# A change to a kernel

A Trainium2 kernel in Tile. Each change is traced through the code before it is run; then its result is given, and at the end why.

## The inputs

From the reference program:

~~~python
D_MODEL = 1024
BATCH = 1
SEQ = 1024
DEPTH = 1
CHUNK = 64
N_PREV_CHUNKS = 8
BAND_CHUNKS = N_PREV_CHUNKS + 1
N_HEADS = 16
HEAD_DIM = 64
D_ATTN = N_HEADS * HEAD_DIM
D_CONV = D_MODEL
CONV_WIDTH = 3
MAX_REL = 256
D_FF = 4 * D_MODEL
N_BRANCHES = 2
EPS = 1e-6
NEG_INF = -1e30
kernel_name = "chunk_causal_hybrid_attn_shortconv_block"
_drawn_inputs = setup_inputs
def setup_inputs(seed: int = 0) -> dict:
    key = jax.random.key(seed)
    ks = jax.random.split(key, 20)
    f32 = jnp.float32
    d_in = 3 * D_ATTN + 3 * D_CONV
    return {
        "x": jax.random.normal(ks[0], (BATCH, SEQ, D_MODEL), f32),
        "norm1_g": 1.0 + 0.05 * jax.random.normal(ks[1], (D_MODEL,), f32),
        "w_in": jax.random.normal(ks[2], (D_MODEL, d_in), f32) * D_MODEL ** -0.5,
        "q_norm_g": 1.0 + 0.05 * jax.random.normal(ks[3], (HEAD_DIM,), f32),
        "k_norm_g": 1.0 + 0.05 * jax.random.normal(ks[4], (HEAD_DIM,), f32),
        "rel_bias": 0.5 * jax.random.normal(ks[5], (N_HEADS, 2 * MAX_REL + 1), f32),
        "conv_w": jax.random.normal(ks[6], (CONV_WIDTH, D_CONV), f32) * CONV_WIDTH ** -0.5,
        "conv_b": 0.02 * jax.random.normal(ks[7], (D_CONV,), f32),
        "w_attn_proj": jax.random.normal(ks[8], (D_ATTN, D_MODEL), f32) * D_ATTN ** -0.5,
        "w_conv_proj": jax.random.normal(ks[9], (D_CONV, D_MODEL), f32) * D_CONV ** -0.5,
        "w_gate": jax.random.normal(ks[10], (D_MODEL, N_BRANCHES * D_MODEL), f32) * D_MODEL ** -0.5,
        "b_gate": 0.02 * jax.random.normal(ks[11], (N_BRANCHES * D_MODEL,), f32),
        "w_out": jax.random.normal(ks[12], (D_MODEL, D_MODEL), f32) * D_MODEL ** -0.5,
        "norm2_g": 1.0 + 0.05 * jax.random.normal(ks[13], (D_MODEL,), f32),
        "w_up": jax.random.normal(ks[14], (D_MODEL, D_FF), f32) * D_MODEL ** -0.5,
        "w_down": jax.random.normal(ks[15], (D_FF, D_MODEL), f32) * D_FF ** -0.5,
    }
def setup_inputs(seed=0):
    import zlib
    import numpy as np
    out = dict(_drawn_inputs(seed))
    spreads = {}
    factors = {'q_norm_g': 8.0, 'k_norm_g': 8.0, 'conv_b': 5.523, 'b_gate': 8.0}
    for name, (base, spread) in spreads.items():
        noise = np.random.default_rng([zlib.crc32(name.encode()), seed]).standard_normal(out[name].shape)
        drawn = base * np.exp(spread * noise) if base else spread * noise
        out[name] = __import__('jax').numpy.asarray(drawn.astype(out[name].dtype))
    for name, factor in factors.items():
        out[name] = (out[name] * factor).astype(out[name].dtype)
    return out
~~~

## The kernel

This version passes the check below. Parts that the changes do not touch are left out, as marked.

~~~python
from contextlib import ExitStack
import concourse.bass as bass
import concourse.tile as tile
from concourse import mybir
from concourse._compat import with_exitstack
from concourse.masks import make_identity
F32 = mybir.dt.float32
F32R = mybir.dt.float32r
AF = mybir.ActivationFunctionType
ALU = mybir.AluOpType
AX = mybir.AxisListType
PSUM = bass.MemoryType.PSUM
DRAM = bass.MemoryType.DRAM
P = 128
S = 1024
D = 1024
NH = 16
DH = 64
FF = 4096
NT = S // P
ND = D // P
HC = 512
EPS = 1e-6
NEG = -1e30
C_BG = 0
C_CW = 16
C_CB = 40
C_GQ = 48
C_GK = 49
C_G1 = 50
C_G2 = 58
NSV = 66
@with_exitstack
def block_kernel(ctx, tc, x, xt, wqkv, wcnv, wgate, wcp, wap, wout, wup, wdown,
# ... lines 35 to 43 stand in the diff
    make_identity(nc, ident)
    ones = const.tile([P, P], F32, name="ones")
    nc.gpsimd.memset(ones[:], 1.0)
    nhalf = const.tile([P, 4], F32, name="nhalf")
    nc.gpsimd.memset(nhalf[:], -0.5)
    gq8 = const.tile([P, 1], F32, name="gq8")
    nc.vector.tensor_scalar(gq8[:], sv[:, C_GQ:C_GQ + 1], DH ** -0.5, None, op0=ALU.mult)
    last = [None]
    def pin(ins):
        if last[0] is not None:
# ... lines 54 to 61 stand in the diff
        return (nc.scalar.copy(hi, src),
                nc.vector.tensor_tensor(lo, src, hi.bitcast(F32), op=ALU.subtract))
    def gate(ins):
        tc.add_manual_dep(ins.ins, last[0].ins.name, mybir.DependencyInfo(
            mybir.DependencyClass.NoSync, mybir.DependencyReason.DATA), reason="order")
        return ins
    def fetch_w(src, shape, name, pool=None):
        raw = (pool or wp[0]).tile([P] + shape, F32, name=f"r_{name}", tag="raw",
                                   bufs=2 if pool else wp[2])
        nc.sync.dma_start(raw[:], src)
        return raw
    def split_w(raw, name, gated=False):
        w = wp[0].tile([P, 2] + list(raw.shape[1:]), F32R, name=f"w_{name}", tag="w", bufs=wp[1])
        ins = split(w[:, 0], w[:, 1], raw[:])
        if gated:
            for i in ins:
                gate(i)
        return w
    def load_w(src, shape, name):
        return split_w(fetch_w(src, shape, name), name)
    def load_t(src, name):
        return [load_w(src[u], [4, P], f"{name}_{u}") for u in range(2)]
    def rstd(y, t, v):
        nc.gpsimd.tensor_tensor(y, v, nhalf[:, :v.shape[1]], op=ALU.pow)
# ... lines 86 to 92 stand in the diff
        return pool.tile([P, HC], F32, name=name, tag=tag)
    def t_stages(src, mov, evac, name, order=None):
        st = {}
        def load():
            st["w"] = load_t(src, name)
        def mm(c, kt):
# ... lines 99 to 123 stand in the diff
    attp = ExitStack()
# ... lines 125 to 134 stand in the diff
        for i in range(parts):
            nc.sync.dma_start(xg[:, i * n:(i + 1) * n], xt[st, :, i * n:(i + 1) * n])
        return xg
    def row_cut(xg, st, parts=1, gated=False):
        so = (st % 4) * P
        h = hT[st // 4]
        n = ND // parts
        for i in range(parts):
            k = slice(i * n, (i + 1) * n)
            g = sv[:, C_G1 + i * n:C_G1 + (i + 1) * n].unsqueeze(2).to_broadcast([P, n, P])
            ins = (nc.vector.tensor_tensor(xg[:, k], xg[:, k], g, op=ALU.mult),)
            ins += split(h[:, 0, k, so:so + P], h[:, 1, k, so:so + P], xg[:, k])
# ... lines 147 to 149 left out
    def row_scale(pool, sts):
        n, a = len(sts), sts[0]
        w = pool.tile([P, 4, 4], F32, name=f"rw{a}", tag="rw")
        ss, v, y, t = (w[:, i, :n] for i in range(4))
        for st in sts:
            xn = pool.tile([P, D], F32, name=f"xn{st}", tag="xn")
            nc.sync.dma_start(xn[:], x[st * P:(st + 1) * P, :])
            nc.scalar.activation(xn[:], xn[:], AF.Square, accum_out=w[:, 0, st - a:st - a + 1])
        nc.gpsimd.tensor_scalar(v, ss, 1.0 / D, EPS, op0=ALU.mult, op1=ALU.add)
        nc.gpsimd.tensor_scalar(rr[:, 1, a:a + n], v, EPS, None, op0=ALU.mult)
        rstd(y, t, v)
        nc.gpsimd.tensor_scalar(t, t, -0.5, 1.5, op0=ALU.mult, op1=ALU.add)
        nc.gpsimd.tensor_tensor(rr[:, 0, a:a + n], y, t, op=ALU.mult)
    PA = [slice(0, DH), slice(DH, P)]
    class Pair:
        pass
    def qkv_stages(p):
        c = Pair()
        c.qq, c.k2, c.qn = [None] * 2, [None] * 2, [None] * 2
        c.raw, c.ws = [None] * 4, [None] * 4
        def fetch(u, pool=None):
            c.raw[u] = fetch_w(wqkv[p, u], [2, 384], f"q{p}_{u}", pool)
        def cut(u, gated=True):
            c.ws[u] = split_w(c.raw[u], f"q{p}_{u}", gated)
        def mm(st, dt):
            hf, s4 = st // 4, st % 4
            def go():
                if st == 0 and dt == 0:
                    c.vt = a1.tile([P, NT, 2, 2, DH], F32R, name=f"vt{p}", tag="vt")
                if s4 == 0 and dt == 0:
                    c.qn[hf] = a1.tile([P, 4, 2, P], F32, name=f"qn{p}_{hf}", tag="qn")
                if dt == 0:
                    c.ps = bank(f"psq{p}_{st}")
                def mms(kt, ps, first, end):
                    for i, j in ps:
                        matmul(c.ps[:, :384], hT[hf][:, i, kt, s4 * P:(s4 + 1) * P],
                               c.ws[kt // 2][:, j, kt % 2, :], first and (i, j) == (0, 0),
                               end and (i, j) == (1, 0))
                if p == 0 and st == 0:
                    mms(dt, ((0, 0), (0, 1)), dt == 0, False)
                    if dt == ND - 1:
                        for kt in range(ND):
                            mms(kt, ((1, 0),), False, kt == ND - 1)
                else:
                    mms(dt, ((0, 0), (0, 1), (1, 0)), dt == 0, dt == ND - 1)
                if dt == ND - 1:
                    evac(st, c.ps)
            return go
        def evac(st, ps):
            hf, s4 = st // 4, st % 4
            qk = ps[:, 0:256].rearrange("p (a b) -> p a b", a=4)
            sq = a1.tile([P, 4, DH], F32, name=f"sq{p}_{st}", tag="sq")
            w = a1.tile([P, 4, 4], F32, name=f"qw{p}_{st}", tag="qw")
            ss, v, y, t = (w[:, i, :] for i in range(4))
            nc.scalar.square(sq[:], qk)
            nc.vector.tensor_reduce(ss, sq[:], axis=AX.X, op=ALU.add)
# ... lines 206 to 222 left out
        def tr_q(hf):
            def go():
                tq = pst.tile([P, HC], F32, name=f"tq{p}_{hf}", tag="tp")
                for s4 in range(4):
                    transpose(tq[:, s4 * P:(s4 + 1) * P], c.qn[hf][:, s4, 0, :])
                hl = a1.tile([P, 2, HC], F32R, name=f"qh{p}_{hf}", tag="qh", bufs=1)
                nc.scalar.activation(hl[:, 0], tq[:], AF.Copy, scale=gq8[:])
                nc.vector.scalar_tensor_tensor(hl[:, 1], tq[:], gq8[:], hl[:, 0].bitcast(F32),
                                               op0=ALU.mult, op1=ALU.subtract)
                c.qq[hf] = [a1.tile([P, 2, HC], F32R, name=f"q{t}{p}_{hf}", tag=f"q{t}")
                            for t in range(2)]
                for t in range(2):
                    for h in range(2):
                        for o in range(2):
                            nc.sync.dma_start(c.qq[hf][t][PA[o], h, :].bitcast(F32),
                                              hl[PA[h], t].bitcast(F32))
            return go
        def tr_k(hf):
            def go():
                tk = pst.tile([P, HC], F32, name=f"tk{p}_{hf}", tag="tp")
                for s4 in range(4):
                    transpose(tk[:, s4 * P:(s4 + 1) * P], c.qn[hf][:, s4, 1, :])
                kh = a1.tile([P, 2, HC], F32R, name=f"kh{p}_{hf}", tag="kh", bufs=1)
                gk = sv[:, C_GK:C_GK + 1]
                nc.scalar.activation(kh[:, 0], tk[:], AF.Copy, scale=gk)
                nc.vector.scalar_tensor_tensor(kh[:, 1], tk[:], gk, kh[:, 0].bitcast(F32),
                                               op0=ALU.mult, op1=ALU.subtract)
                k2 = c.k2[hf] = a1.tile([P, 2, HC], F32R, name=f"k2{p}_{hf}", tag="k2", bufs=3)
                for h in range(2):
                    for t in range(2):
                        nc.sync.dma_start(k2[PA[t], h, :].bitcast(F32), kh[PA[h], t].bitcast(F32))
            return go
        tiles = [[mm(st, dt) for dt in range(ND)] for st in range(NT)]
        return c, fetch, cut, tiles, [[tr_q(hf), tr_k(hf)] for hf in range(2)]
# ... lines 257 to 262 left out
        bt = biast[p, h] = a2.tile([P, 5 * P], F32, name=f"b{p}_{h}", tag="bias")
# ... lines 264 to 266 left out
    def unit_stages(p, c, m, h):
        lo = slice(h * DH, h * DH + DH)
        pr = {}
        def scores(b):
# ... lines 271 to 274 left out
            def go():
                sc = pss.tile([P, 2 * HC], F32, name=f"s{p}_{h}_{i}", tag="s")
                for f in range(2):
                    a, e = max(k0, f * HC), min(k1, (f + 1) * HC)
                    if a < e:
                        o = f * HC
# ... lines 281 to 283 left out
                pt = a2.tile([P, 5 * P], F32, name=f"p{p}_{h}_{i}", tag="pr", bufs=4)
                sm = a2.tile([P, 3], F32, name=f"sm{p}_{h}_{i}", tag="sm", bufs=4)
                pw = pt[:, :w]
                nc.vector.tensor_tensor_reduce(pw, sc[:, k0:k1], biast[p, h][:, 5 * P - w:], -1.0,
                                               3e38, ALU.add, ALU.min, sm[:, 0:1])
                nc.scalar.activation(pw, pw, AF.Exp, bias=sm[:, 0:1], scale=-1.0,
                                     accum_out=sm[:, 1:2])
                nc.vector.reciprocal(sm[:, 2:3], sm[:, 1:2])
                nc.vector.tensor_scalar(pw, pw, sm[:, 2:3], None, op0=ALU.mult)
                pr[b] = (pt, k0)
                if i == NT - 1:
                    load_bias(p + 1, h)
            return go
        j0 = max(0, 2 * m - 4)
        items = [(j, (0, 1)) for j in range(max(0, 2 * m - 3), 2 * m + 1)]
        if 2 * m - 4 >= 0:
            items.append((2 * m - 4, (0,)))
        items.append((2 * m + 1, (1,)))
        groups, n = [[]], 0
        for it in items:
            if n + len(it[1]) > 4:
                groups.append([])
                n = 0
            groups[-1].append(it)
            n += len(it[1])
        st = {"n": 0}
        def tr(g):
            def go():
                tp = pst.tile([P, HC], F32, name=f"tp{p}_{h}_{m}_{g}", tag="tp")
                n = 0
                for j, bs in groups[g]:
                    for b in bs:
                        src, k0 = pr[b]
                        transpose(tp[:, n * P:(n + 1) * P], src[:, j * P - k0:(j + 1) * P - k0])
                        n += 1
                pt = st[g] = a2.tile([P, 2, HC], F32R, name=f"pt{p}_{h}_{m}_{g}", tag="pt", bufs=3)
                split(pt[:, 0, :n * P], pt[:, 1, :n * P], tp[:, :n * P])
            return go
        def pv(g):
            def go():
                if g == 0:
                    st["av"] = psv.tile([P, 2 * P], F32, name=f"av{p}_{h}_{m}", tag="av")
# ... lines 326 to 331 left out
                               st["n"] == 0, st["n"] == 2 * len(items) - 1)
                        st["n"] += 1
                    n += len(bs)
                if g == len(groups) - 1:
                    if m % 2 == 0 and h == 0:
                        c.ao = a2.tile([P, 4 * P], F32, name=f"ao{p}_{m}", tag="ao")
                    tm = a2.tile([DH, 2 * P], F32, name=f"tm{p}_{h}_{m}", tag="tm", bufs=1)
                    nc.scalar.copy(tm[:], av[DH:P, :])
# ... lines 340 to 346 stand in the diff
        vs = [pv(g) for g in range(k)] + [skip] * (3 - k)
        return [scores(0), scores(1)], ts, vs
    now = [0]
    due = {}
    def later(n, f):
        due.setdefault(now[0] + n, []).append(f)
    def step():
# ... lines 354 to 356 left out
    def weave(main, fill):
        done = 0
        for n, f in enumerate(main):
# ... lines 360 to 365 left out
    def plan_weights(fetch, cut):
        for n, u, f in ((18, 0, fetch), (18, 1, fetch), (24, 0, cut), (32, 1, cut),
                        (38, 2, fetch), (38, 3, fetch), (60, 2, cut), (62, 3, cut)):
            later(n, lambda f=f, u=u: f(u))
    QN, VN = [7], [7]
    pairs = [qkv_stages(p) for p in range(NH // 2)]
    cur, fetch, cut, tiles, trs = pairs[0]
    with tc.tile_pool(name="ln1", bufs=2) as ln1:
        xs = {0: row_load(ln1, 0, 2)}
        for u in range(4):
            fetch(u, ln1 if u < 2 else None)
# ... lines 377 to 385 left out
        plan_weights(*pairs[1][1:3])
        banks = [(psmm, "mm")] * 2 + [(pst, "tp")] * 3 + [(psmm, "mm")] * 2 + [(psv, "av")]
        for st in range(NT):
            for n, f in enumerate(tiles[st]):
                f()
                if n == 0:
                    if st + 4 < NT:
                        xs[st + 4] = row_load(ln1, st + 4)
                    if st in (1, 3, 5):
                        row_scale(ln1, list(range(st + 2, min(st + 4, NT))))
                if n == 1 and st + 2 < NT:
# ... lines 397 to 403 left out
        banks = [(psmm, "mm")] * 2
    dg = [None]
    def diag(st):
        def go():
            if st == 0:
                dg[0] = a1.tile([P, NT, P], F32, name="dg", tag="qh", bufs=1)
            gate(nc.vector.tensor_scalar(dg[0][:, st, :], ident[:], rr[:, 0, st:st + 1], None,
                                         op0=ALU.mult))
        return go
    def spread_rows(c):
        def go():
            ps = pst.tile([P, HC], F32, name=f"rb{c}", tag="tp")
            for s4 in range(4):
                matmul(ps[:, s4 * P:(s4 + 1) * P], ones[:], dg[0][:, 4 * c + s4, :], True, True)
            nc.scalar.copy(rb[:, c * HC:(c + 1) * HC], ps[:])
        return go
    att2 = ExitStack()
# ... lines 421 to 432 stand in the diff
    NG = 5
    for p in range(NH // 2):
        nxt = None
        if p + 1 < NH // 2:
            nxt, fetch, cut, tiles, ntrs = pairs[p + 1]
            if p + 2 < NH // 2:
                plan_weights(*pairs[p + 2][1:3])
            fl = sum(tiles, [])
            fill = (fl[:10] + trs[1][:1] + fl[10:14] + trs[1][1:] + fl[14:42] + ntrs[0][:1]
                    + fl[42:46] + ntrs[0][1:] + fl[46:])
            if p == 0:
                for st in range(NT):
# ... lines 445 to 447 left out
        else:
            gs = sum([gate_stages(t) for t in range(NG)], [])
# ... lines 450 to 452 left out
        for m in range(4):
            for h in range(2):
                u = unit_stages(p, cur, m, h)
                if prev is not None:
                    t, v = prev[1], prev[2]
                    main += [u[0][0], t[0], t[1], u[0][1], t[2], v[0], v[1], v[2]]
                else:
                    main += [u[0][0], skip, skip, u[0][1]] + [skip] * 4
                prev = u
        if nxt is None:
            t, v = prev[1], prev[2]
            main += [t[0], t[1], v[0], t[2], v[1], v[2]]
        weave(main, fill)
# ... lines 466 to 612 stand in the diff
    c = np.ascontiguousarray
# ... lines 614 to 624 stand in the diff
    sv = np.concatenate([
        g["b_gate"].reshape(16, P).T,
        g["conv_w"].reshape(24, P).T,
        g["conv_b"].reshape(8, P).T,
        np.tile(g["q_norm_g"], 2)[:, None],
        np.tile(g["k_norm_g"], 2)[:, None],
# ... lines 631 to 639 stand in the diff
    import concourse.bacc as _bacc
    from concourse.bass_utils import run_bass_kernel_spmd as _run
    nc = _bacc.Bacc("TRN2", target_bir_lowering=False, num_devices=1)
    arrays, args = {}, []
    for name, a in _layout(inputs).items():
        arrays[f"in_{name}_dram"] = a
        args.append(nc.dram_tensor(f"in_{name}_dram", a.shape, mybir.dt.from_np(a.dtype),
                                   kind="ExternalInput").ap())
    args.append(nc.dram_tensor("out_0_dram", (D, S), F32, kind="ExternalOutput").ap())
# ... lines 649 to 651 left out
    import numpy as np
    return np.ascontiguousarray(r.results[0]["out_0_dram"].T)[None]
~~~

## The check

Each version is built for the chip and then run in the instruction-level simulator with its race detector on. The run must end, and the outputs must be finite and agree with the reference within bounds. A version can fail by a data race, a semaphore race, a deadlock, NaN or inf, wrong values, a read of memory that it has not written, or a refusal by the build. The simulator fills memory that was never written with NaN and refuses most reads of bytes that still belong to an earlier tile. Tile gives a tile its slot at its first write; tiles of one tag take their slots in the order in which the code first writes them, while other ready work may be reordered; a deadlock over slots is found when the kernel is built.

## Change 1, to the kernel above

~~~diff
--- before.py
+++ after.py
@@ -35,9 +35,7 @@
                  biasw, svec, out):
     nc = tc.nc
     const = ctx.enter_context(tc.tile_pool(name="const", bufs=1))
-    apool = ctx.enter_context(tc.tile_pool(name="apool", bufs=2))
     dram = ctx.enter_context(tc.tile_pool(name="dram", bufs=1, space=DRAM))
-    psmm = ctx.enter_context(tc.tile_pool(name="psmm", bufs=2, space=PSUM))
     sv = const.tile([P, NSV], F32, name="sv")
     nc.scalar.dma_start(sv[:], svec)
     ident = const.tile([P, P], F32, name="ident")
@@ -54,8 +52,8 @@
             tc.add_manual_dep(ins.ins, last[0].ins.name, mybir.DependencyInfo(
                 mybir.DependencyClass.NoSync, mybir.DependencyReason.DATA), reason="order")
         last[0] = ins
-    def matmul(ps, lhsT, rhs, start, stop):
-        pin(nc.tensor.matmul(ps, lhsT, rhs, start=start, stop=stop))
+    def matmul(ps, lhsT, rhs, start, stop, chain=False):
+        pin(nc.tensor.matmul(ps, lhsT, rhs, start=start, stop=stop, skip_group_check=chain))
     def transpose(o, i):
         pin(nc.tensor.transpose(o, i, ident[:]))
     def split(hi, lo, src):
@@ -86,7 +84,6 @@
         nc.gpsimd.tensor_tensor(t, y, y, op=ALU.mult)
         nc.gpsimd.tensor_tensor(t, t, v, op=ALU.mult)
     turn = [0]
-    banks = [(psmm, "mm")] * 2
     def bank(name):
         pool, tag = banks[turn[0] % len(banks)]
         turn[0] += 1
@@ -99,25 +96,22 @@
             def go():
                 if kt == 0:
                     st[c] = bank(f"ps_{name}_{c}")
-                w = st["w"][kt // 4]
+                w = st["w"][kt % 2]
                 for n, (i, j) in enumerate(((0, 0), (1, 0), (0, 1))):
-                    matmul(st[c][:], w[:, i, kt % 4, :], mov[c][:, j, kt, :],
+                    matmul(st[c][:], w[:, i, kt // 2, :], mov[c][:, j, kt, :],
                            kt == 0 and n == 0, kt == ND - 1 and n == 2)
                 if kt == ND - 1:
                     evac(c, st[c])
             return go
         return load, [[mm(c, kt) for kt in range(ND)] for c in range(2)]
-    def t_layout(*a):
-        load, halves = t_stages(*a)
-        load()
-        for h in halves:
-            for f in h:
-                f()
-    def new_act(name):
-        return [apool.tile([P, 2, ND, HC], F32R, name=f"{name}{c}", tag="act") for c in range(2)]
-    hT = new_act("hT")
+    hpool = ExitStack()
+    apool = hpool.enter_context(tc.tile_pool(name="apool", bufs=2))
+    hT = [apool.tile([P, 2, ND, HC], F32R, name=f"hT{c}", tag="act") for c in range(2)]
     rr = const.tile([P, 2, NT], F32, name="rr")
     rb = const.tile([P, S], F32, name="rb")
+    psm = ExitStack()
+    psmm = psm.enter_context(tc.tile_pool(name="psmm", bufs=2, space=PSUM))
+    banks = [(psmm, "mm")] * 2
     att = ExitStack()
     a1 = att.enter_context(tc.tile_pool(name="a1", bufs=2))
     wp = (a1, 6, 2)
@@ -125,10 +119,14 @@
     pst = attp.enter_context(tc.tile_pool(name="pst", bufs=3, space=PSUM))
     pss = attp.enter_context(tc.tile_pool(name="pss", bufs=1, space=PSUM))
     psv = attp.enter_context(tc.tile_pool(name="psv", bufs=1, space=PSUM))
-    aoD = [[dram.tile([P, HC], F32, name=f"aoD{p}_{c}") for c in range(2)]
-           for p in range(NH // 2)]
+    aoD = [dram.tile([P, S], F32, name=f"aoD{p}") for p in range(NH // 2)]
     gD = [dram.tile([P, S], F32, name=f"gD{t}") for t in range(16)]
     mcD = [dram.tile([P, S], F32, name=f"mcD{t}") for t in range(ND)]
+    yD = [dram.tile([P, S], F32, name=f"yD{t}") for t in range(ND)]
+    mD = [dram.tile([P, S], F32, name=f"mD{t}") for t in range(ND)]
+    x2D = [dram.tile([P, S], F32, name=f"x2D{t}") for t in range(ND)]
+    h2D = [dram.tile([P, S], F32, name=f"h2D{t}") for t in range(ND)]
+    uD = [dram.tile([P, S], F32, name=f"uD{t}") for t in range(FF // P)]
     def row_load(pool, st, parts=1):
         xg = pool.tile([P, ND, P], F32, name=f"xt{st}", tag="xt", bufs=4)
         n = ND // parts
@@ -340,7 +338,7 @@
                     nc.vector.tensor_tensor(c.ao[lo, (m % 2) * 2 * P:(m % 2 + 1) * 2 * P],
                                             av[0:DH, :], tm[:], op=ALU.add)
                     if m % 2 and h:
-                        nc.sync.dma_start(aoD[p][m // 2][:], c.ao[:])
+                        nc.sync.dma_start(aoD[p][:, (m // 2) * HC:(m // 2 + 1) * HC], c.ao[:])
             return go
         k = len(groups)
         ts = [tr(g) for g in range(k)] + [skip] * (3 - k)
@@ -421,12 +419,13 @@
     a2 = att2.enter_context(tc.tile_pool(name="a2", bufs=2, side="right"))
     for h in range(2):
         load_bias(0, h)
+    gp = (a1, "sq", 2)
     def gate_stages(t):
         def ev(c, ps):
-            g = a1.tile([P, HC], F32, name=f"gp{t}_{c}", tag="sq")
+            g = gp[0].tile([P, HC], F32, name=f"gp{t}_{c}", tag=gp[1], bufs=gp[2])
             nc.vector.tensor_tensor(g[:], ps[:], rb[:, c * HC:(c + 1) * HC], op=ALU.mult)
             nc.sync.dma_start(gD[t][:, c * HC:(c + 1) * HC], g[:])
-        load, halves = t_stages(wgate[t], hT, ev, f"g{t}")
+        load, halves = t_stages(wgate[t // 2, 2 * (t % 2):2 * (t % 2) + 2], hT, ev, f"g{t}")
         halves[0][0] = (lambda f: lambda: (load(), f()))(halves[0][0])
         return halves[0] + halves[1]
     prev = None
@@ -466,147 +465,345 @@
         cur, trs = nxt, ntrs
     att2.close()
     attp.close()
-    wpool = ctx.enter_context(tc.tile_pool(name="wpool", bufs=2, side="right"))
-    psx = ctx.enter_context(tc.tile_pool(name="psx", bufs=6, space=PSUM))
-    banks = [(psx, "x")] * 3 + [(psmm, "mm")] + [(psx, "x")] * 3 + [(psmm, "mm")]
-    for t in range(NG, 16):
-        if t == NG + 2:
-            wp = (wpool, 7, 2)
-        for f in gate_stages(t):
-            f()
     att.close()
-    acc = [[None] * 2 for _ in range(ND)]
-    with tc.tile_pool(name="bpool", bufs=2) as bpool:
-        yc = [bpool.tile([P, 2, ND, HC], F32R, name=f"yc{c}", tag="b") for c in range(2)]
-        with tc.tile_pool(name="cv", bufs=1) as cv:
-            rb2 = cv.tile([P, S], F32, name="rb2")
-            nc.vector.tensor_tensor(rb2[:], rb[:], rb[:], op=ALU.mult)
-            for t in range(ND):
-                cs = cv.tile([P, S], F32, name=f"cs{t}", tag="cs")
-                u = cv.tile([P, S + 2], F32, name=f"u{t}", tag="u")
-                y = cv.tile([P, S], F32, name=f"y{t}", tag="y")
-                def ev_c(c, ps):
-                    cc = slice(c * HC, (c + 1) * HC)
-                    nc.vector.tensor_tensor(cs[:, cc], ps[:], rb2[:, cc], op=ALU.mult)
-                def ev_x(c, ps):
-                    nc.vector.tensor_tensor(u[:, 2 + c * HC:2 + (c + 1) * HC], ps[:],
-                                            cs[:, c * HC:(c + 1) * HC], op=ALU.mult)
-                def ev_b(c, ps):
-                    yy = y[:, c * HC:(c + 1) * HC]
-                    nc.vector.tensor_tensor(yy, ps[:], yy, op=ALU.mult)
-                    split(yc[c][:, 0, t, :], yc[c][:, 1, t, :], yy)
-                t_layout(wcnv[1, t], hT, ev_c, f"c{t}")
-                nc.gpsimd.memset(u[:, 0:2], 0.0)
-                t_layout(wcnv[2, t], hT, ev_x, f"x{t}")
-                cw = [sv[:, C_CW + 8 * j + t:C_CW + 8 * j + t + 1] for j in range(3)]
-                nc.vector.tensor_scalar(y[:], u[:, 2:], cw[2], sv[:, C_CB + t:C_CB + t + 1],
-                                        op0=ALU.mult, op1=ALU.add)
-                for j in (1, 0):
-                    nc.vector.scalar_tensor_tensor(y[:], u[:, j:j + S], cw[j], y[:],
-                                                   op0=ALU.mult, op1=ALU.add)
-                nc.vector.tensor_tensor(y[:], y[:], rb[:], op=ALU.mult)
-                t_layout(wcnv[0, t], hT, ev_b, f"b{t}")
-        aoT = new_act("aoT")
-        with tc.tile_pool(name="mg", bufs=2) as mg:
-            for p in range(NH // 2):
-                for c in range(2):
-                    a = mg.tile([P, HC], F32, name=f"a{p}_{c}", tag="a")
-                    nc.sync.dma_start(a[:], aoD[p][c][:])
-                    split(aoT[c][:, 0, p, :], aoT[c][:, 1, p, :], a[:])
-            def gate_of(t, c):
-                g = mg.tile([P, HC], F32, name=f"gl{t}_{c}", tag="gl")
-                nc.sync.dma_start(g[:], gD[t][:, c * HC:(c + 1) * HC])
-                nc.scalar.activation(g[:], g[:], AF.Sigmoid, bias=sv[:, C_BG + t:C_BG + t + 1])
-                return g
-            for t in range(ND):
-                def ev(c, ps, t=t):
-                    g = gate_of(ND + t, c)
-                    nc.vector.tensor_tensor(g[:], ps[:], g[:], op=ALU.mult)
-                    nc.sync.dma_start(mcD[t][:, c * HC:(c + 1) * HC], g[:])
-                t_layout(wcp[t], yc, ev, f"cp{t}")
-            mT = [bpool.tile([P, 2, ND, HC], F32R, name=f"mT{c}", tag="b") for c in range(2)]
-            for t in range(ND):
-                def ev(c, ps, t=t):
-                    g = gate_of(t, c)
-                    mc = mg.tile([P, HC], F32, name=f"mc{t}_{c}", tag="mc")
-                    nc.sync.dma_start(mc[:], mcD[t][:, c * HC:(c + 1) * HC])
-                    nc.vector.tensor_tensor(g[:], ps[:], g[:], op=ALU.mult)
-                    nc.vector.tensor_tensor(g[:], g[:], mc[:], op=ALU.add)
-                    split(mT[c][:, 0, t, :], mT[c][:, 1, t, :], g[:])
-                t_layout(wap[t], aoT, ev, f"ap{t}")
-        h2T = new_act("h2T")
-        apl = ctx.enter_context(tc.tile_pool(name="apl", bufs=1, side="right"))
-        rb2 = rb
-        ssq = [apl.tile([P, HC], F32, name=f"ssq{c}") for c in range(2)]
-        for t in range(ND):
-            def ev(c, ps, t=t):
-                a = acc[t][c] = apl.tile([P, HC], F32, name=f"acc{t}_{c}")
+    psm.close()
+    ps8 = ctx.enter_context(tc.tile_pool(name="ps8", bufs=8, space=PSUM))
+    js = [ctx.enter_context(tc.tile_pool(name="jsa", bufs=2, side="right")), None]
+    wk = ctx.enter_context(tc.tile_pool(name="wk", bufs=1, side="right"))
+    banks = [(ps8, "x")]
+    wp = (wk, 7, 5)
+    class Work:
+        def __init__(self, name, e, stg, tt, side="right"):
+            self.stack, self.n = ExitStack(), (e, stg, tt)
+            self.pool = self.stack.enter_context(tc.tile_pool(name=name, bufs=1, side=side))
+        def e(self, name):
+            return self.pool.tile([P, HC], F32, name=name, tag="e", bufs=self.n[0])
+        def stg(self, name):
+            return self.pool.tile([P, S], F32, name=name, tag="stg", bufs=self.n[1])
+        def tt(self, name):
+            return self.pool.tile([P, HC], F32, name=name, tag="tt", bufs=self.n[2])
+    bw = Work("bwa", 4, 4, 4)
+    PROD = {1: ("a11", 0), 2: ("a12", 1), 3: ("s4", 2), 4: ("a22", 6), 5: ("s1", 3),
+            6: ("s2", 4), 7: ("s3", 5)}
+    ORDER = (1, 2, 6, 7, 5, 4, 3)
+    def etile(name):
+        return bw.e(name)
+    def slot(j, name, fetch):
+        b = []
+        for r in range(2):
+            src = bw.stg(f"b{name}{j}_{r}")
+            fetch(src[:], 2 * j + r)
+            b.append([src[:, cols(c)] for c in range(2)])
+        o = js[j // 2].tile([P, 7, 2, HC], F32R, name=f"o{name}{j}", tag="js")
+        def put(i, x):
+            split(o[:, i, 0, :], o[:, i, 1, :], x)
+        def minus(i, x, y):
+            t = bw.tt(f"t{name}{j}_{i}")
+            nc.gpsimd.tensor_tensor(t[:], x, y, op=ALU.subtract)
+            put(i, t[:])
+            return t[:]
+        put(0, b[0][0])
+        t1 = minus(3, b[0][1], b[0][0])
+        put(1, b[1][0])
+        t2 = minus(4, b[1][1], t1)
+        put(2, b[1][1])
+        minus(5, b[1][1], b[0][1])
+        minus(6, b[1][0], t2)
+        return o
+    def from_dram(tiles, first=0):
+        return lambda dst, kt: nc.sync.dma_start(dst, tiles[first + kt][:])
+    def cols(c):
+        return slice(c * HC, (c + 1) * HC)
+    def weights(src, name):
+        a = {}
+        for n, k in enumerate(("a11", "a12", "a21", "a22")):
+            a[k] = fetch_w(src[n], [4, P], f"{name}_{k}")
+        w = {i: split_w(a[PROD[i][0]], f"{name}_{i}") for i in (1, 2)}
+        for k, x, y, op in (("s1", "a21", "a22", ALU.add), ("s2", "s1", "a11", ALU.subtract),
+                            ("s3", "a11", "a21", ALU.subtract), ("s4", "a12", "s2", ALU.subtract)):
+            if k in ("s1", "s2"):
+                a[k] = wk.tile([P, 4, P], F32, name=f"{name}_{k}", tag="ss", bufs=2)
+            else:
+                a[k] = a[{"s3": "a21", "s4": "a12"}[k]]
+            nc.gpsimd.tensor_tensor(a[k][:], a[x][:], a[y][:], op=op)
+        for i in ORDER[2:]:
+            w[i] = split_w(a[PROD[i][0]], f"{name}_{i}")
+        return w
+    def mms(ps, w, o, i, j, start, stop, chain):
+        x = o[j]
+        for n, (u, v) in enumerate(((0, 0), (1, 0), (0, 1))):
+            matmul(ps[:], w[i][:, u, j, :], x[:, PROD[i][1], v, :], start and n == 0,
+                   stop and n == 2, chain)
+    def snap(ps, name):
+        e = etile(name)
+        nc.scalar.copy(e[:], ps[:])
+        return e
+    def product(src, o, name, ev, wide=False, between=None):
+        w = weights(src, name)
+        if not wide:
+            a = bank(f"pa_{name}")
+            def whole(ps, i, start, stop):
+                for j in range(4):
+                    mms(ps, w, o, i, j, start and j == 0, stop and j == 3, True)
+            whole(a, 1, True, True)
+            if ev.sums:
+                ev.add(0, 0, a, True, False)
+            else:
+                s1 = snap(a, f"s1_{name}")
+            c = bank(f"pc_{name}")
+            whole(c, 2, True, True)
+            if ev.sums:
+                ev.add(0, 0, c, False, True)
+            else:
+                ev.put(0, 0, c, s1)
+            whole(a, 6, False, True)
+            if ev.sums:
+                ev.add(1, 0, a, True, False)
+            else:
+                u2 = snap(a, f"u2_{name}")
+            b = bank(f"pb_{name}")
+            whole(b, 7, True, True)
+            if ev.sums:
+                ev.add(1, 1, b, True, False)
+            else:
+                s7 = snap(b, f"s7_{name}")
+            whole(a, 5, False, True)
+            if ev.sums:
+                ev.add(1, 1, a, False, True)
+            else:
+                ev.put(1, 1, a, s7)
+            whole(b, 4, False, True)
+            if ev.sums:
+                ev.add(1, 0, b, False, True)
+            else:
+                ev.put(1, 0, b, u2)
+            whole(a, 3, False, True)
+            if ev.sums:
+                ev.add(0, 1, a, True, True)
+            else:
+                ev.put(0, 1, a, None)
+            return
+        ps = {}
+        for j in range(4):
+            for i in ORDER:
+                if j == 0:
+                    ps[i] = bank(f"p{i}_{name}")
+                mms(ps[i], w, o, i, j, j == 0, j == 3, False)
+            if between and j < 3:
+                between(j)
+        s1 = snap(ps[1], f"s1_{name}")
+        u2, u4 = etile(f"u2_{name}"), etile(f"u4_{name}")
+        nc.vector.tensor_tensor(u2[:], ps[6][:], s1[:], op=ALU.add)
+        if ev.sums:
+            ev.add(0, 0, ps[2], True, False)
+            ev.add(0, 0, s1, False, True)
+        else:
+            ev.put(0, 0, ps[2], s1)
+        nc.vector.tensor_tensor(u4[:], ps[5][:], u2[:], op=ALU.add)
+        nc.vector.tensor_tensor(u2[:], ps[7][:], u2[:], op=ALU.add)
+        if not ev.sums:
+            v = etile(f"u5_{name}")
+            nc.vector.tensor_tensor(v[:], ps[7][:], u4[:], op=ALU.add)
+        for (r, cc), p, e in (((0, 1), 3, u4), ((1, 0), 4, u2)):
+            if ev.sums:
+                ev.add(r, cc, ps[p], True, False)
+                ev.add(r, cc, e, False, True)
+            else:
+                ev.put(r, cc, ps[p], e)
+        if ev.sums:
+            ev.add(1, 1, ps[7], True, False)
+            ev.add(1, 1, u4, False, True)
+        else:
+            ev.put(1, 1, None, v)
+        if between:
+            between(3)
+    class Put:
+        sums = False
+        def __init__(self, put):
+            self.put = put
+    class Add:
+        sums = True
+        def __init__(self, add):
+            self.add = add
+    def total(ps, e):
+        if ps is None or e is None:
+            return ps or e
+        nc.vector.tensor_tensor(e[:], ps[:], e[:], op=ALU.add)
+        return e
+    def times(out, ps, e, x):
+        v = total(ps, e)
+        (nc.vector if v is ps else nc.gpsimd).tensor_tensor(out, v[:], x, op=ALU.mult)
+    def value(out, ps, e):
+        if ps is None or e is None:
+            nc.scalar.copy(out, (ps or e)[:])
+        else:
+            nc.vector.tensor_tensor(out, ps[:], e[:], op=ALU.add)
+    def phase(jobs, o, nxt):
+        made = [None] * 4
+        def build(j):
+            if nxt:
+                made[j] = nxt(j)
+        for n, (src, name, ev) in enumerate(jobs):
+            first, end = n == 0, n == len(jobs) - 1
+            product(src, o, name, ev, first or end, build if end else None)
+        return made
+    def fetch_h(d, kt):
+        nc.sync.dma_start(d.rearrange("p (s q) -> p s q", s=NT),
+                          xt[:, :, kt, :].rearrange("s p q -> p s q"))
+        nc.vector.scalar_tensor_tensor(d, d, sv[:, C_G1 + kt:C_G1 + kt + 1], rb[:],
+                                       op0=ALU.mult, op1=ALU.mult)
+    ho = [None] * 4
+    for j in range(2):
+        ho[j] = slot(j, "h", fetch_h)
+    gp = (bw.pool, "e", bw.n[0])
+    for f in gate_stages(NG):
+        f()
+    hpool.close()
+    js[1] = ctx.enter_context(tc.tile_pool(name="jsb", bufs=2))
+    for j in range(2, 4):
+        ho[j] = slot(j, "h", fetch_h)
+    def gate_job(i):
+        def put(r, c, ps, e):
+            g = total(ps, e)
+            if g is ps:
+                g = snap(ps, f"gp{i}_{r}{c}")
+            nc.sync.dma_start(gD[2 * i + r][:, cols(c)], g[:])
+        return wgate[i], f"g{i}", Put(put)
+    cvs = ExitStack()
+    cv = cvs.enter_context(tc.tile_pool(name="cv", bufs=1))
+    def conv_jobs(i):
+        st = {}
+        def put_c(r, c, ps, e):
+            if "u" not in st:
+                st["u"] = cv.tile([P, 2, S + 2], F32, name=f"u{i}", tag="u")
+                nc.gpsimd.memset(st["u"][:, :, 0:2], 0.0)
+            value(st["u"][:, r, 2 + c * HC:2 + (c + 1) * HC], ps, e)
+        def put_x(r, c, ps, e):
+            u = st["u"][:, r, 2 + c * HC:2 + (c + 1) * HC]
+            times(u, ps, e, u)
+            st["n"] = st.get("n", 0) + 1
+            if st["n"] == 4:
+                y = st["y"] = cv.tile([P, 2, S], F32, name=f"y{i}", tag="y")
+                for q in range(2):
+                    t = 2 * i + q
+                    cw = [sv[:, C_CW + 8 * n + t:C_CW + 8 * n + t + 1] for n in range(3)]
+                    nc.scalar.activation(y[:, q], st["u"][:, q, 2:], AF.Identity, scale=cw[2],
+                                         bias=sv[:, C_CB + t:C_CB + t + 1])
+                    for n in (1, 0):
+                        nc.vector.scalar_tensor_tensor(y[:, q], st["u"][:, q, n:n + S], cw[n],
+                                                       y[:, q], op0=ALU.mult, op1=ALU.add)
+        def put_b(r, c, ps, e):
+            y = st["y"][:, r, cols(c)]
+            times(y, ps, e, y)
+            nc.sync.dma_start(yD[2 * i + r][:, cols(c)], y)
+        return [(wcnv[k, i], f"{n}{i}", Put(f))
+                for k, n, f in ((1, "c", put_c), (2, "x", put_x), (0, "b", put_b))]
+    jobs = [gate_job(3)] + sum([conv_jobs(i) for i in range(4)], [])
+    jobs += [gate_job(i) for i in range(4, 8)]
+    yo = phase(jobs, ho, lambda j: slot(j, "y", from_dram(yD)))
+    cvs.close()
+    bw.stack.close()
+    bw = Work("bwb", 4, 3, 4)
+    xws = ExitStack()
+    xw = xws.enter_context(tc.tile_pool(name="xw", bufs=1))
+    def gate_of(t, c):
+        g = xw.tile([P, HC], F32, name=f"gl{t}_{c}", tag="gl", bufs=4)
+        nc.sync.dma_start(g[:], gD[t][:, cols(c)])
+        nc.scalar.activation(g[:], g[:], AF.Sigmoid, bias=sv[:, C_BG + t:C_BG + t + 1])
+        return g
+    def cp_job(i):
+        def put(r, c, ps, e):
+            t = 2 * i + r
+            g = gate_of(ND + t, c)
+            times(g[:], ps, e, g[:])
+            nc.sync.dma_start(mcD[t][:, cols(c)], g[:])
+        return wcp[i], f"cp{i}", Put(put)
+    ao = phase([cp_job(i) for i in range(4)], yo, lambda j: slot(j, "a", from_dram(aoD)))
+    def ap_job(i):
+        def put(r, c, ps, e):
+            t = 2 * i + r
+            g = gate_of(t, c)
+            mc = xw.tile([P, HC], F32, name=f"mc{t}_{c}", tag="mc", bufs=2)
+            nc.sync.dma_start(mc[:], mcD[t][:, cols(c)])
+            times(g[:], ps, e, g[:])
+            nc.vector.tensor_tensor(g[:], g[:], mc[:], op=ALU.add)
+            nc.sync.dma_start(mD[t][:, cols(c)], g[:])
+        return wap[i], f"ap{i}", Put(put)
+    mo = phase([ap_job(i) for i in range(4)], ao, lambda j: slot(j, "m", from_dram(mD)))
+    ssq = xw.tile([P, S], F32, name="ssq")
+    sp = xw.tile([P, S], F32, name="sp")
+    nc.vector.tensor_scalar(sp[:], rb[:], 1.0, None, op0=ALU.add)
+    nc.vector.reciprocal(sp[:], sp[:])
+    nc.vector.tensor_tensor(sp[:], sp[:], rb[:], op=ALU.mult)
+    def out_job(i):
+        blocks = {}
+        def block(r, c):
+            if (r, c) not in blocks:
+                t = 2 * i + r
+                a = blocks[r, c] = xw.tile([P, HC], F32, name=f"x{t}_{c}", tag="gl", bufs=4)
                 nc.sync.dma_start(a.rearrange("p (s q) -> p s q", s=4),
-                                    xt[4 * c:4 * c + 4, :, t, :].rearrange("s p q -> p s q"))
-                nc.vector.tensor_tensor(a[:], ps[:], a[:], op=ALU.add)
-                g2 = sv[:, C_G2 + t:C_G2 + t + 1]
-                hi = h2T[c][:, 0, t, :]
-                nc.scalar.activation(hi, a[:], AF.Copy, scale=g2)
-                nc.vector.scalar_tensor_tensor(h2T[c][:, 1, t, :], a[:], g2, hi.bitcast(F32),
-                                               op0=ALU.mult, op1=ALU.subtract)
+                                  xt[4 * c:4 * c + 4, :, t, :].rearrange("s p q -> p s q"))
+            return blocks[r, c]
+        def add(r, c, x, first, end):
+            t, a = 2 * i + r, block(r, c)
+            nc.vector.tensor_tensor(a[:], x[:], a[:], op=ALU.add)
+            if end:
+                nc.sync.dma_start(x2D[t][:, cols(c)], a[:])
+                h = etile(f"h{t}_{c}")
+                nc.vector.scalar_tensor_tensor(h[:], a[:], sv[:, C_G2 + t:C_G2 + t + 1],
+                                               sp[:, cols(c)], op0=ALU.mult, op1=ALU.mult)
+                nc.sync.dma_start(h2D[t][:, cols(c)], h[:])
                 if t == 0:
-                    nc.scalar.square(ssq[c][:], a[:])
+                    nc.scalar.square(ssq[:, cols(c)], a[:])
                 else:
-                    sq = apl.tile([P, HC], F32, name=f"sq{t}_{c}", tag="sq2")
+                    sq = xw.tile([P, HC], F32, name=f"sq{t}_{c}", tag="mc", bufs=2)
                     nc.scalar.square(sq[:], a[:])
-                    nc.vector.tensor_tensor(ssq[c][:], ssq[c][:], sq[:], op=ALU.add)
-            t_layout(wout[t], mT, ev, f"o{t}")
-    def mean_square(c):
+                    nc.gpsimd.tensor_tensor(ssq[:, cols(c)], ssq[:, cols(c)], sq[:], op=ALU.add)
+        return wout[i], f"o{i}", Add(add)
+    h2o = phase([out_job(i) for i in range(4)], mo, lambda j: slot(j, "n", from_dram(h2D)))
+    def up_job(i):
+        def put(r, c, ps, e):
+            t = 2 * i + r
+            e = total(ps, e)
+            if e is ps:
+                e = snap(ps, f"ur{t}_{c}")
+            nc.vector.scalar_tensor_tensor(e[:], e[:], 0.0, e[:], op0=ALU.max, op1=ALU.mult)
+            nc.sync.dma_start(uD[t][:, cols(c)], e[:])
+        return wup[i], f"u{i}", Put(put)
+    uo = phase([up_job(i) for i in range(16)], h2o, lambda j: slot(j, "u0", from_dram(uD)))
+    ms = rb
+    for c in range(2):
         ps = bank(f"ss2_{c}")
-        cc = slice(c * HC, (c + 1) * HC)
-        matmul(ps[:], ones[:], ssq[c][:], True, True)
-        nc.vector.tensor_scalar(rb2[:, cc], ps[:], 1.0 / D, EPS, op0=ALU.mult, op1=ALU.add)
-        nc.vector.reciprocal(rb2[:, cc], rb2[:, cc])
-    with tc.tile_pool(name="mlp", bufs=2) as mlp:
-        NK = FF // 256
-        def up(k):
-            ut = mlp.tile([P, 2, 2, S], F32R, name=f"ut{k}", tag="ut")
-            def ev(f):
-                def go(c, ps):
-                    q = mlp.tile([P, HC], F32, name=f"rq{k}_{f}_{c}", tag="rq")
-                    cc = slice(c * HC, (c + 1) * HC)
-                    nc.vector.scalar_tensor_tensor(q[:], ps[:], 0.0, rb2[:, cc],
-                                                   op0=ALU.max, op1=ALU.mult)
-                    nc.vector.tensor_tensor(q[:], ps[:], q[:], op=ALU.mult)
-                    split(ut[:, 0, f, cc], ut[:, 1, f, cc], q[:])
-                return go
-            s = [t_stages(wup[2 * k + f], h2T, ev(f), f"u{k}_{f}") for f in range(2)]
-            for f in range(2):
-                s[f][0]()
-            for c in range(2):
-                for f in range(2):
-                    for n, g in enumerate(s[f][1][c]):
-                        g()
-                        if k == 0 and c == 0 and n == 3:
-                            mean_square(f)
-            return ut
-        def down(k, ut):
-            wd = [[load_w(wdown[2 * k + f, n], [4, P], f"d{k}_{f}_{n}") for f in range(2)]
-                  for n in range(2)]
-            for t in range(ND):
-                for c in range(2):
-                    ps = bank(f"pd{k}_{t}_{c}")
-                    cc = slice(c * HC, (c + 1) * HC)
-                    m = 0
-                    for f in range(2):
-                        for i, j in ((0, 0), (1, 0), (0, 1)):
-                            matmul(ps[:], wd[t // 4][f][:, i, t % 4, :], ut[:, j, f, cc],
-                                   m == 0, m == 5)
-                            m += 1
-                    a = acc[t][c]
-                    nc.vector.tensor_tensor(a[:], ps[:], a[:], op=ALU.add)
-                    if k == NK - 1:
-                        nc.sync.dma_start(out[t * P:(t + 1) * P, cc], a[:])
-        ut = up(0)
-        for k in range(NK):
-            nxt = up(k + 1) if k + 1 < NK else None
-            down(k, ut)
-            ut = nxt
+        matmul(ps[:], ones[:], ssq[:, cols(c)], True, True)
+        m = ms[:, cols(c)]
+        nc.vector.tensor_scalar(m, ps[:], 1.0 / D, EPS, op0=ALU.mult, op1=ALU.add)
+        for _ in range(2):
+            nc.vector.tensor_tensor(m, m, sp[:, cols(c)], op=ALU.mult)
+        nc.vector.reciprocal(m, m)
+    xws.close()
+    bw.stack.close()
+    bw = Work("bwc", 2, 2, 2)
+    accp = ctx.enter_context(tc.tile_pool(name="accp", bufs=1))
+    acc = [accp.tile([P, S], F32, name=f"acc{t}") for t in range(ND)]
+    def down_job(k, i):
+        def add(r, c, x, first, end):
+            t = 2 * i + r
+            a = acc[t][:, cols(c)]
+            if k == 0 and first:
+                nc.scalar.copy(a, x[:])
+            else:
+                nc.vector.tensor_tensor(a, x[:], a, op=ALU.add)
+            if k == 3 and end:
+                x2 = etile(f"xr{t}_{c}")
+                nc.sync.dma_start(x2[:], x2D[t][:, cols(c)])
+                nc.vector.tensor_tensor(a, a, ms[:, cols(c)], op=ALU.mult)
+                nc.vector.tensor_tensor(a, a, x2[:], op=ALU.add)
+                nc.sync.dma_start(out[t * P:(t + 1) * P, cols(c)], a)
+        return wdown[k, i], f"d{k}_{i}", Add(add)
+    for k in range(4):
+        nxt = (lambda j, k=k: slot(j, f"u{k + 1}", from_dram(uD, 8 * k + 8))) if k < 3 else None
+        uo = phase([down_job(k, i) for i in range(4)], uo, nxt)
+    bw.stack.close()
 def _layout(inputs):
     import numpy as np
     g = {k: np.asarray(v) for k, v in inputs.items()}
@@ -614,11 +811,11 @@
     w_in = g["w_in"]
     w = w_in[:, :3072].reshape(4, 2, P, 3, 8, P).transpose(4, 0, 2, 1, 3, 5)
     wqkv = c(w).reshape(8, 4, P, 2, 384)
-    def units(a):
-        n = a.shape[1] // P
-        return c(a.reshape(2, 4, P, n, P).transpose(3, 0, 2, 1, 4))
-    wcnv = np.stack([units(w_in[:, 3072 + 1024 * i:4096 + 1024 * i]) for i in range(3)])
-    wdown = c(g["w_down"].reshape(32, P, 2, 4, P).transpose(0, 2, 1, 3, 4))
+    def pairs(a):
+        n = a.shape[1] // 256
+        return c(a.reshape(4, 2, P, n, 2, P).transpose(3, 4, 1, 2, 0, 5)).reshape(n, 4, P, 4, P)
+    wcnv = np.stack([pairs(w_in[:, 3072 + 1024 * i:4096 + 1024 * i]) for i in range(3)])
+    wdown = np.stack([pairs(g["w_down"][1024 * i:1024 * i + 1024]) for i in range(4)])
     xt = c(g["x"][0].reshape(8, P, 8, P).transpose(0, 3, 2, 1))
     idx = np.clip(np.arange(P)[:, None] - np.arange(5 * P)[None, :] + 512, -256, 256) + 256
     biasw = c(g["rel_bias"][:, idx])
@@ -631,9 +828,9 @@
         g["norm1_g"].reshape(8, P).T,
         g["norm2_g"].reshape(8, P).T], axis=1)
     return {
-        "x": c(g["x"][0]), "xt": xt, "wqkv": wqkv, "wcnv": c(wcnv), "wgate": units(g["w_gate"]),
-        "wcp": units(g["w_conv_proj"]), "wap": units(g["w_attn_proj"]),
-        "wout": units(g["w_out"]), "wup": units(g["w_up"]), "wdown": wdown,
+        "x": c(g["x"][0]), "xt": xt, "wqkv": wqkv, "wcnv": c(wcnv), "wgate": pairs(g["w_gate"]),
+        "wcp": pairs(g["w_conv_proj"]), "wap": pairs(g["w_attn_proj"]),
+        "wout": pairs(g["w_out"]), "wup": pairs(g["w_up"]), "wdown": c(wdown),
         "biasw": biasw, "svec": c(sv),
     }
 def kernel(**inputs):
~~~

### Trace

1. Hunks in order.
 - `psmm` and `apool` move from `ctx` into `psm` and `hpool`; `matmul` gains `chain`.
 - `t_stages` indexes `w` by `kt % 2` and `kt // 2`; `t_layout` and `new_act` go.
 - `aoD` becomes one [P, S] tile per pair; `yD`, `mD`, `x2D`, `h2D`, `uD` are new DRAM tiles.
 - `gate_stages` takes pool and tag from `gp`.
 - The matmuls after attention, apart from gate tile 5 and the mean-square sum, become seven-product block multiplications: pools `ps8`, `jsa`, `jsb`, `wk`, `bwa`/`bwb`/`bwc`, `cv`, `xw`, `accp`.
 - `_layout` uses `pairs`.

2. Layout. `a.reshape(4, 2, P, n, 2, P)` has K as (j, u, p) and N as (n, r, q). `transpose(3, 4, 1, 2, 0, 5)` gives (n, r, u, p, j, q), so block 2r+u is output row r and K parity u. `weights` names them a11, a12, a21, a22 in that order. `slot` loads `2 * j + r`, the same K parity. For gate t=5, `wgate[2, 2:4]` is r=1 with u=0,1, and `w[kt % 2][:, i, kt // 2, :]` reads tile kt correctly. w_up gives n=16 and each `wdown` slab n=4, matching the job counts.

3. Algebra. s1=a21+a22, s2=s1-a11, s3=a11-a21, s4=a12-s2. Slot entries: b11, b21, b22, t1=b12-b11, t2=b22-t1, b22-b12, b21-t2. `PROD` pairs them in Winograd's form with product 4 negated. Narrow: bank a is P1, then P1+P6, then +P5, then +P3; bank b is P7, then P7+P4. Outputs are P1+P2; a+P7 for (1,1); b+u2 for (1,0); a for (0,1). All are right. Wide: u4=P5+u2 is formed before u2 takes P7, so v=P7+u4, P3+u4 and P4+u2 are right.

4. Is continuing an accumulation after reading it legal? `whole(a, 6, False, True)` follows a copy of the same bank. The Trainium skill's PSUM page says a matmul without the first flag adds where the bit is set, that engine reads leave the bits alone, and that a synchronised read mid-group is allowed. Each tile is a full 2 KiB bank, so no other group's start clears it. `skip_group_check=chain` covers the simulator's group check.

5. In-place weights. s3 lands in the a21 tile after s1 read it; s4 lands in a12 after `split_w` for product 2. Tile orders both. The `w` tag holds seven for seven products; the next product's first waits on matmuls already issued. `raw` has five against four, and `ss` two against two. No cycle.

6. Scaling. `hT` carries only g1, so `gate_stages(5)` still multiplies by `rb`. `fetch_h` multiplies by g1 and `rb`, so new gate and conv jobs need no factor. Gates 0-4 come from attention, 5 here, 6-7 from job 3, 8-15 from jobs 4-7. Conv: u=c*x, the columns 0:2 are zeroed for both r, and taps read `n:n + S`; `put_b` multiplies. The MLP uses sp=rb/(1+rb); relu squared yields sp², and ms becomes 1/((mean+eps)·sp²), cancelling it. `rb` is overwritten as `ms` after `sp` is made and after its last old reader.

7. DRAM handoffs. yD is complete before the final gate jobs, whose last builds the yo slots. For mD, `between(j)` runs after j=0,1,2 and reads tiles 0-5 from jobs 0-2; tiles 6 and 7 come from job 3's evacuation, which precedes `between(3)`. h2D is the same. Down slab k+1 reads `uD[8k+8..8k+15]`, written by the up phase; the top index is 31.

8. The `js` slots. jsa holds tiles 0,1 and jsb 2,3. New tile 0 needs old tile 0 free; its last readers are the wide product's j=0 matmuls, which precede `between(0)`. The j-outer loop makes this hold for every j. First and last jobs are wide, using seven of eight banks.

9. Space, in bytes. Constants 288+512+512+32+32+64+4096=5536. `jsa` 57344, `wk` 28672+10240+4096=43008.
 - hT live: 65536, bwa 32768; total 204192.
 - conv: jsb 57344, bwa 32768, cv 8224+8192; total 212416.
 - xw: bwb 28672, jsb 57344, xw 20480; total 212384.
 - down: bwc 16384, jsb 57344, accp 32768; total 212384.
 The limit is about 208 KiB (about 212,800); slack in the four stages summed here is at least about 400. It fits, with no constant tile seen elsewhere. Pool closing is last-in first-out on each side.

10. Do the `e` tiles of bwc, two slots, deadlock? Wide, k=3: s1 and u2 live. `ev.add(0, 0, s1, False, True)` consumes s1, then `x2` takes that slot and is released by the residual add, then u4 takes it. At (0,1) `x2` needs a slot while u2 and u4 are both live. u2's last reader is the (1,0) add into acc[2i+1], which does not depend on that x2; neither does u2's P7 update. That vector work is ready and can be scheduled first, freeing u2 for x2(0,1), then x2(1,0). u4 is freed by the (1,1) add. No circular dependence; it needs only reordering of ready work.

11. `tt` with two slots in bwc: t1, t2, t5, t6. t6 reads t2, so it must take t5's slot. Slots come from a free pool, and t5 is free after its split. Strict rotation would collide, but allocation goes by free slots. In bwb, four `e` slots cover s1, u2, u4, v or u2, u4, h.

12. Operand rules. GpSimd reads only SBUF: `times` uses it only when v is the e tile, and weight sums, slot differences and ssq are SBUF. VectorE reads at most one PSUM tensor in `total`, `value` and the adds. `put_x` fires the taps after four distinct blocks. Blocks under `gl` need at most four. ssq for row 0 is written by square at (0,0) and (0,1) before the (1,0) and (1,1) adds.

13. Weighing: algebra, scaling, handoffs and space all close. The riskiest new access is the `x2` load in bwc's two `e` slots, closed by the (1,0) add reading u2 independently of it. Residual doubt lies in that slot pressure and the narrow byte margin. The forecast is a pass.

Verdict before the run: it passes the check (chance of passing: 77 in 100).

### Result

The version passed the check. It also gave the right result on a Trainium2 chip.

## Why change 1 passed

A near version deadlocked:

~~~text
DeadlockException: Deadlock detected!
Tile u1_7873 (needed by I-7874, InstMemset from kernel.py::659) is waiting for a slot of tag 'u' of pool 'cv' (bufs=1); all of that tag's slots are held by u0_7452.
Tile r_x0_a12_7525 (needed by I-7526, InstDMACopy from kernel.py::69) is waiting for a slot of tag 'raw' of pool 'wk' (bufs=6); all of that tag's slots are held by r_c0_a11_7387, r_c0_a12_7389, r_c0_a21_7391, r_c0_a22_7393, r_g3_a22_7246, r_x0_a11_7523.
Tile w_g3_4_7271 (needed by I-7272, InstTensorCopy from kernel.py::60) is waiting for a slot of tag 'w' of pool 'wk' (bufs=5); all of that tag's slots are held by w_g3_1_7256, w_g3_2_7259, w_g3_5_7268, w_g3_6_7262, w_g3_7_7265.
[cut]
~~~

From that version to this one (the hunks that bear on the fault; 13 others are left out):

~~~diff
--- before.py
+++ after.py
@@ -472,5 +472,5 @@
     wk = ctx.enter_context(tc.tile_pool(name="wk", bufs=1, side="right"))
     banks = [(ps8, "x")]
-    wp = (wk, 5, 6)
+    wp = (wk, 7, 5)
     class Work:
         def __init__(self, name, e, stg, tt, side="right"):
@@ -519,9 +519,15 @@
         for n, k in enumerate(("a11", "a12", "a21", "a22")):
             a[k] = fetch_w(src[n], [4, P], f"{name}_{k}")
+        w = {i: split_w(a[PROD[i][0]], f"{name}_{i}") for i in (1, 2)}
         for k, x, y, op in (("s1", "a21", "a22", ALU.add), ("s2", "s1", "a11", ALU.subtract),
                             ("s3", "a11", "a21", ALU.subtract), ("s4", "a12", "s2", ALU.subtract)):
-            a[k] = wk.tile([P, 4, P], F32, name=f"{name}_{k}", tag="ss", bufs=3)
+            if k in ("s1", "s2"):
+                a[k] = wk.tile([P, 4, P], F32, name=f"{name}_{k}", tag="ss", bufs=2)
+            else:
+                a[k] = a[{"s3": "a21", "s4": "a12"}[k]]
             nc.gpsimd.tensor_tensor(a[k][:], a[x][:], a[y][:], op=op)
-        return {i: split_w(a[PROD[i][0]], f"{name}_{i}") for i in ORDER}
+        for i in ORDER[2:]:
+            w[i] = split_w(a[PROD[i][0]], f"{name}_{i}")
+        return w
     def mms(ps, w, o, i, j, start, stop, chain):
         x = o[j]
~~~

The tightest place is a wide product. `for j in range(4):` runs outside `for i in ORDER:`, so product 1's last matmul (j=3) comes after the j=0 matmuls of products 4 and 3. `pin` chains each matmul to the one before it, so all seven `w` tiles of the product must be live together. `wp = (wk, 7, 5)` gives tag `w` seven slots.

The near version had `wp = (wk, 5, 6)`. Its message shows `w_g3_4_7271` waiting, with the slots held by `w_g3_1`, `w_g3_2`, `w_g3_5`, `w_g3_6` and `w_g3_7`. These are the first five of `ORDER`, and g3 is the first, wide job. None can be released until its j=3 matmul, which stands behind product 4's j=0 matmul, which needs the missing tile. The waits of `r_x0_a12` and `u1` are likely downstream: `r_g3_a22` is held for the split into `w_g3_4`. The message is cut, so further cycles are not excluded.

The deciding rule comes from the code (matmul order against slot count) and is confirmed by the message. The larger `w` is partly paid for by `raw` 6 to 5 and `ss` 3 to 2: `wk` goes from 38912 to 43008 bytes. Putting s4 into the a12 tile needs product 2 split first, and putting s3 into the a21 tile needs s1 formed first; the new `weights` keeps both orders.

The trace in hindsight. Step 5 decided it: "The `w` tag holds seven for seven products". It did not say why seven must be live at once; the j-outer loop in step 8 supplies that, and step 13 ranked another access as riskiest. The byte sums of step 9 recount as written (212416 at most among the four stages summed, about 400 spare), but they rest on left-out lines holding no further constant tile. Step 10 leaned on the scheduler reordering ready work and step 11 on allocation by free slot; the pass settles both doubts for this build, as well as the space margin.

To carry over. When a matmul loop is turned so that several weight tiles are each used once per outer trip, count the tiles live between first and last use under the pinned matmul order, and compare that count with the tag's `bufs`.
